# A change to a kernel

A Trainium2 kernel in Tile. Each change is traced through the code before it is run; then its result is given, and at the end why.

## The inputs

From the reference program:

~~~python
D_MODEL = 1024
BATCH = 1
SEQ = 256
DEPTH = 2
D_MIX = D_MODEL
SB_WIDTH = D_MIX // 2
CONV_WIDTH = D_MIX - SB_WIDTH
SB_HEAD_DIM = 64
SB_HEADS = SB_WIDTH // SB_HEAD_DIM
CONV_K = 3
Q_BLOCK = 128
D_FF = 7 * D_MODEL // 2
N_EXPERTS = 8
TOP_K = 2
D_PLE = 256
N_DENSE = (DEPTH + 1) // 2
N_MOE = DEPTH // 2
D_IN_PROJ = 3 * SB_WIDTH + 3 * CONV_WIDTH
EPS = 1e-6
kernel_name = "hybrid_stickbreak_shortconv_moe_ple"
_drawn_inputs = setup_inputs
def setup_inputs(seed: int = 0) -> dict:
    key = jax.random.key(seed)
    ks = jax.random.split(key, 24)
    def nrm(k, shape, scale):
        return jax.random.normal(k, shape, jnp.float32) * scale
    def gain(k, shape):
        return 1.0 + 0.02 * jax.random.normal(k, shape, jnp.float32)
    return {
        "x": nrm(ks[0], (BATCH, SEQ, D_MODEL), 1.0),
        "p": nrm(ks[1], (DEPTH, BATCH, SEQ, D_PLE), 1.0),
        "mix_norm_g": gain(ks[2], (DEPTH, D_MODEL)),
        "w_in": nrm(ks[3], (DEPTH, D_MODEL, D_IN_PROJ), D_MODEL ** -0.5),
        "q_norm_g": gain(ks[4], (DEPTH, SB_HEAD_DIM)),
        "k_norm_g": gain(ks[5], (DEPTH, SB_HEAD_DIM)),
        "conv_w": nrm(ks[6], (DEPTH, CONV_K, CONV_WIDTH), CONV_K ** -0.5),
        "conv_b": nrm(ks[7], (DEPTH, CONV_WIDTH), 0.02),
        "attn_out_g": gain(ks[8], (DEPTH, SB_WIDTH)),
        "conv_out_g": gain(ks[9], (DEPTH, CONV_WIDTH)),
        "w_o": nrm(ks[10], (DEPTH, D_MIX, D_MODEL), D_MIX ** -0.5),
        "ffn_norm_g": gain(ks[11], (DEPTH, D_MODEL)),
        "dense_w1": nrm(ks[12], (N_DENSE, D_MODEL, D_FF), D_MODEL ** -0.5),
        "dense_w3": nrm(ks[13], (N_DENSE, D_MODEL, D_FF), D_MODEL ** -0.5),
        "dense_w2": nrm(ks[14], (N_DENSE, D_FF, D_MODEL), D_FF ** -0.5),
        "router_w": nrm(ks[15], (N_MOE, D_MODEL, N_EXPERTS), D_MODEL ** -0.5),
        "moe_w1": nrm(ks[16], (N_MOE, N_EXPERTS, D_MODEL, D_FF), D_MODEL ** -0.5),
        "moe_w3": nrm(ks[17], (N_MOE, N_EXPERTS, D_MODEL, D_FF), D_MODEL ** -0.5),
        "moe_w2": nrm(ks[18], (N_MOE, N_EXPERTS, D_FF, D_MODEL), D_FF ** -0.5),
        "ple_norm_g": gain(ks[19], (DEPTH, D_MODEL)),
        "ple_gate_w": nrm(ks[20], (DEPTH, D_MODEL, D_MODEL), D_MODEL ** -0.5),
        "ple_proj_w": nrm(ks[21], (DEPTH, D_PLE, D_MODEL), D_PLE ** -0.5),
    }
def setup_inputs(seed=0):
    import zlib
    import numpy as np
    out = dict(_drawn_inputs(seed))
    spreads = {}
    factors = {'q_norm_g': 3.925,
     'k_norm_g': 7.594,
     'attn_out_g': 2.98,
     'conv_out_g': 2.71,
     'ple_norm_g': 29.512,
     'ffn_norm_g': 3.111}
    for name, (base, spread) in spreads.items():
        noise = np.random.default_rng([zlib.crc32(name.encode()), seed]).standard_normal(out[name].shape)
        drawn = base * np.exp(spread * noise) if base else spread * noise
        out[name] = __import__('jax').numpy.asarray(drawn.astype(out[name].dtype))
    for name, factor in factors.items():
        out[name] = (out[name] * factor).astype(out[name].dtype)
    return out
~~~

## The kernel

This version passes the check below. Parts that the changes do not touch are left out, as marked.

~~~python
from contextlib import ExitStack
import concourse.bass as bass
import concourse.tile as tile
from concourse import mybir
from concourse._compat import with_exitstack
F32 = mybir.dt.float32
BF16 = mybir.dt.bfloat16
F32R = mybir.dt.float32r
I32 = mybir.dt.int32
AF = mybir.ActivationFunctionType
ALU = mybir.AluOpType
AX = mybir.AxisListType
PSUM = bass.MemoryType.PSUM
P = 128
D = 1024
S = 256
NT = S // P
KD = D // P
NE = 8
# ... lines 20 to 25 stand in the diff
C_W, C_B = 64, 88
G_Q, G_K = 96, 98
ROUTER = 100
NPAR = 164
C_ID, C_LT, C_GT, C_ONE, C_IOTA, C_E = 0, 128, 256, 384, 512, 640
NCONST = 704
@with_exitstack
def trunk(ctx: ExitStack, tc: tile.TileContext, a, out):
    nc = tc.nc
    pool = lambda name, bufs=1, **k: ctx.enter_context(tc.tile_pool(name=name, bufs=bufs, **k))
    const = pool("const")
    state = pool("state")
    rawp = pool("rawp", 9)
    wp = pool("wp", 3)
    xp = pool("xp", 2)
    small = pool("small", 2)
    junkp = pool("junkp", 1)
    acc = pool("acc", 4, space=PSUM)
    mm = pool("mm", 2, space=PSUM)
    tp = pool("tp", 2, space=PSUM)
    par = const.tile([P, NPAR], F32, name="par")
    nc.scalar.dma_start(par, a["par"])
    cst = const.tile([P, NCONST], F32, name="cst")
    ident = cst[:, C_ID:C_ID + P]
    lt = cst[:, C_LT:C_LT + P]
    gt = cst[:, C_GT:C_GT + P]
    ones = cst[:, C_ONE:C_ONE + P]
    iota = cst[:, C_IOTA:C_IOTA + P]
    elow = cst[:, C_E:C_E + 64].rearrange("p (e f) -> p e f", f=NE)
    mhalf = const.tile([P, 8], F32, name="mhalf")
    nc.vector.memset(mhalf, -0.5)
    gqk = const.tile([P, 2], F32, name="gqk")
    nc.vector.scalar_tensor_tensor(gqk, par[:, G_Q:G_Q + 2], 0.125, par[:, G_K:G_K + 2],
                                   op0=ALU.mult, op1=ALU.mult)
    h = [state.tile([P, D], F32, name=f"h{t}") for t in range(NT)]
    def load(src, w=2048):
# ... lines 62 to 70 stand in the diff
        for i in range(pieces):
            cs = slice(i * n, (i + 1) * n)
# ... lines 73 to 81 stand in the diff
        nc.tensor.matmul(ps, lh, rh, start=False, stop=stop)
    def rstd(dst, ss, n):
        ms = small.tile(list(ss.shape), F32, tag="ms", name="ms")
        nc.vector.tensor_scalar(ms, ss, 1.0 / n, EPS, op0=ALU.mult, op1=ALU.add)
        nc.gpsimd.tensor_tensor(dst, ms, mhalf[:, 0:ss.shape[-1]], op=ALU.pow)
    class TokenRstd:
        def __init__(self):
            self.ss = small.tile([P, 2, NT], F32, tag="ss", name="ss")
            self.r = None
        def part(self, n):
            for t in range(NT):
                junk = junkp.tile([P, 512], BF16, tag="junk", name="junk")
                nc.scalar.activation(junk, h[t][:, n * 512:(n + 1) * 512], AF.Square,
                                     accum_out=self.ss[:, n, t:t + 1])
        def done(self):
            nc.vector.tensor_add(self.ss[:, 0, :], self.ss[:, 0, :], self.ss[:, 1, :])
            self.r = small.tile([P, NT], F32, tag="r", name="r")
            rstd(self.r, self.ss[:, 0, :], D)
    def scaled_split(dh, dl, src, g):
        nc.scalar.activation(dh, src, AF.Identity, scale=g)
        nc.vector.scalar_tensor_tensor(dl, src, g, dh.bitcast(F32), op0=ALU.mult, op1=ALU.subtract)
    def x_tiles():
        return (xp.tile([P, KD, S], F32R, tag="xh", name="xh"),
                xp.tile([P, KD, S], F32R, tag="xl", name="xl"))
    class Transposed:
        def __init__(self, g0):
            self.g0 = g0
            self.h, self.l = x_tiles()
            self.rs = TokenRstd()
        def step(self, k, pl=tp, tag="t"):
            pt = pl.tile([P, 512], F32, tag=tag, name="pt")
            for t in range(NT):
                for kk in range(2):
                    nc.tensor.transpose(pt[:, kk * S + t * P:kk * S + (t + 1) * P],
                                        h[t][:, (k + kk) * P:(k + kk + 1) * P], ident)
            for kk in range(2):
                scaled_split(self.h[:, k + kk, :], self.l[:, k + kk, :], pt[:, kk * S:(kk + 1) * S],
                             par[:, self.g0 + k + kk:self.g0 + k + kk + 1])
        def rest(self):
            self.step(4)
            self.step(6)
            self.rs.part(0)
            self.rs.part(1)
            self.rs.done()
    def run(chunks, between=()):
        between = dict(between)
        for i, c in enumerate(chunks):
# ... lines 129 to 140 stand in the diff
            ts = slice(t * P, (t + 1) * P)
# ... lines 142 to 151 stand in the diff
    def banks(name, pl=acc, tag="acc"):
# ... lines 153 to 173 stand in the diff
            qT, kT = qk[:, 0], qk[:, 1]
            v = a1.tile([P, NT, 512], F32, tag="v", name="v")
            qn = {}
            def tokens_in():
                for t in range(NT):
                    nc.sync.dma_start(h[t], a["x"][t])
                rs.part(0)
                rs.part(1)
                rs.done()
                nc.sync.dma_start(cst, a["cst"])
            def qkv_done(j):
                def done(t, ps):
                    rt = rs.r[:, t:t + 1]
                    if j == 2:
                        nc.scalar.activation(v[:, t, :], ps, AF.Identity, scale=rt)
                        return
                    sq = a1.tile([P, 512], F32, tag="sq", name="sq")
                    nc.scalar.activation(sq, ps, AF.Square, scale=rt)
                    s8 = small.tile([P, NH], F32, tag="s8", name="s8")
                    nc.vector.reduce_sum(s8, sq.rearrange("p (a d) -> p a d", d=DH), axis=AX.X)
                    r8 = small.tile([P, NH], F32, tag="r8", name="r8")
                    rstd(r8, s8, DH)
                    nc.vector.tensor_scalar(r8, r8, rt, None, op0=ALU.mult)
                    n = ap.tile([P, 512], F32, tag="qn", name="qn")
                    nc.vector.tensor_mul(n.rearrange("p (a d) -> p a d", d=DH),
                                         ps.rearrange("p (a d) -> p a d", d=DH),
                                         r8.rearrange("p (a o) -> p a o", o=1).broadcast_to([P, NH, DH]))
                    qn[j, t] = n
                return done
# ... lines 203 to 216 left out
            def spread():
# ... lines 218 to 222 left out
                nc.scalar.copy(rbc, prb[:, 0:S])
                nc.scalar.activation(r2bc, prb[:, 0:S], AF.Square)
            mh, ml = x_tiles()
            sqs = [a1.tile([P, S], F32, tag=f"sqs{i}", name="sqs") for i in range(2)]
            def mixed(i, k, src):
                gcol = (G_ATT, G_CONV)[i] + l * 4 + k
                scaled_split(mh[:, i * 4 + k, :], ml[:, i * 4 + k, :], src, par[:, gcol:gcol + 1])
                if k == 0:
                    nc.scalar.activation(sqs[i], src, AF.Square)
                else:
                    sq = ap.tile([P, S], F32, tag="sqk", name="sqk")
                    nc.scalar.activation(sq, src, AF.Square)
# ... lines 235 to 237 left out
            def scores(i):
                hp, hs = i // 2, slice(i % 2 * DH, (i % 2 + 1) * DH)
# ... lines 240 to 259 left out
                nc.vector.tensor_sub(lb, lb, later[:, 0:384])
                w = ap.tile([P, 3, P], F32, tag="tt", name="w", bufs=4)
                nc.scalar.activation(w.rearrange("p c q -> p (c q)"), lb, AF.Exp)
                nc.gpsimd.tensor_mul(w[:, 0:3:2, :], w[:, 0:3:2, :], mask)
                hd[i] = w
            def values(i):
                hp, hs = i // 2, slice(i % 2 * DH, (i % 2 + 1) * DH)
                w = hd.pop(i)
                if i % 2 == 0:
                    hd["po"] = tp.tile([P, 512], F32, tag="t", name="po")
                po = hd["po"]
                hc = slice(i * DH, (i + 1) * DH)
                nc.tensor.matmul(po[hs, 0:S], v[:, 0, hc], w.rearrange("p c q -> p (c q)")[:, 0:S],
                                 start=True, stop=False)
                nc.tensor.matmul(po[hs, P:S], v[:, 1, hc], w[:, 2, :], start=False, stop=True)
                if i % 2 == 1:
                    mixed(0, hp, po[:, 0:S])
            g = a1.tile([P, 4, S + 2], F32, tag="g", name="g")
            nc.vector.memset(g[:, :, 0:2], 0.0)
# ... lines 279 to 285 stand in the diff
                for k in range(KD):
                    mm3(ps[:, 0:S], wh[:, k, ms], wl[:, k, ms], xh[:, k, :], xl[:, k, :],
                        start=(k == 0), stop=(k == KD - 1))
                if j == 0:
                    nc.vector.tensor_mul(g[:, c, 2:], ps[:, 0:S], r2bc)
                elif j == 1:
                    nc.vector.tensor_mul(g[:, c, 2:], ps[:, 0:S], g[:, c, 2:])
                else:
                    bs = a1.tile([P, S], F32, tag="bs", name="bs")
                    nc.vector.tensor_mul(bs, ps[:, 0:S], rbc)
                    cv = ap.tile([P, S], F32, tag="cv", name="cv")
                    tap = lambda i: par[:, C_W + l * 12 + i * 4 + c:C_W + l * 12 + i * 4 + c + 1]
                    nc.vector.tensor_scalar(cv, g[:, c, 2:], tap(2), par[:, C_B + l * 4 + c:C_B + l * 4 + c + 1],
                                            op0=ALU.mult, op1=ALU.add)
                    for i in (1, 0):
                        nc.vector.scalar_tensor_tensor(cv, g[:, c, i:i + S], tap(i), cv,
                                                       op0=ALU.mult, op1=ALU.add)
                    nc.vector.tensor_mul(cv, cv, bs)
                    mixed(1, c, cv)
            chunks = []
# ... lines 306 to 313 stand in the diff
                    chunks.append(lambda j=j, c=c: conv_chunk(j, c))
            if l:
                put(0, xt.rest)
            else:
                put(1, tokens_in)
            put(5, head_T(0, 0))
            put(6, head_T(0, 1))
            put(8, spread)
            put(9, head_T(1, 0))
            put(10, head_T(1, 1))
            for i in range(NH):
                put(11 + i + 4, lambda i=i: values(i))
                put(11 + i + 2, lambda i=i: weigh(i))
                put(11 + i, lambda i=i: scores(i))
            put(8, lambda: tc.keep_in_program_order(nc.scalar.preload_act_table_set("natural_log_exp_and_others")))
            run(chunks, between)
            rm = [None, None]
            wait = []
            def part_rstd(i):
                pss_ = tp.tile([P, 512], F32, tag="t", name="pss")
                for t in range(NT):
                    nc.tensor.matmul(pss_[:, t:t + 1], sqs[i][:, t * P:(t + 1) * P], ones[:, 0:1],
                                     start=True, stop=True)
                rm[i] = small.tile([P, NT], F32, tag=f"rm{i}", name="rm")
                rstd(rm[i], pss_[:, 0:NT], 512)
                while wait:
                    wait.pop(0)()
            def out_done(i, n):
                def done(t, ps):
                    def add():
                        hn = h[t][:, n * 512:(n + 1) * 512]
                        nc.vector.scalar_tensor_tensor(hn, ps, rm[i][:, t:t + 1], hn, op0=ALU.mult, op1=ALU.add)
                    if rm[i] is None:
                        wait.append(add)
# ... lines 348 to 354 stand in the diff
            c2(); c3()
            part_rstd(1)
            c4(); c5()
            nxt = after()
            c6()
            nxt.step(0)
            c7()
            nxt.step(2)
            return nxt
    def hidden_T(m, fp):
        pt = tp.tile([P, 512], F32, tag="t", name="pt")
        for c in range(4):
            nc.tensor.transpose(pt[:, c * P:(c + 1) * P], m[:, c * P:(c + 1) * P], ident)
        th = fp.tile([P, 4, P], F32R, tag="th", name="th")
        tl = fp.tile([P, 4, P], F32R, tag="tl", name="tl")
        pv = pt.rearrange("p (c q) -> p c q", q=P)
        nc.scalar.copy(th, pv)
        nc.vector.tensor_sub(tl, pv, th.bitcast(F32))
        return th, tl
    def dense(l, xt):
        with tc.tile_pool(name="ffn", bufs=4) as fp:
# ... lines 376 to 382 stand in the diff
                        if accs[t][n] is None:
                            accs[t][n] = acc.tile([P, 512], F32, tag="acc", name="y")
                        th, tl = hts[t]
                        for c in range(2):
                            mm3(accs[t][n], th[:, hf * 2 + c, :], tl[:, hf * 2 + c, :],
                                wh[:, c, ns], wl[:, c, ns],
                                start=(b == 0 and hf == 0 and c == 0),
                                stop=(b == NB - 1 and hf == 1 and c == 1))
            prev = None
            for b in range(NB):
                ss = {}
                ms = {}
                def gate_done(t, ps):
                    ss[t] = fp.tile([P, 512], F32, tag="s", name="s")
                    nc.scalar.activation(ss[t], ps, AF.Silu, scale=xt.rs.r[:, t:t + 1])
                def up_done(t, ps):
# ... lines 399 to 406 stand in the diff
                    nxt = [hidden_T(ms[0], fp)]
                    down(b - 1, 1, prev)
                    nxt.append(hidden_T(ms[1], fp))
                    prev = nxt
                else:
                    prev = [hidden_T(ms[t], fp) for t in range(NT)]
            down(NB - 1, 0, prev)
            down(NB - 1, 1, prev)
            for n in range(2):
                for t in range(NT):
                    hn = h[t][:, n * 512:(n + 1) * 512]
                    nc.vector.tensor_add(hn, hn, accs[t][n])
    class Route:
        def __init__(self, l):
            self.l = l
            self.rs = TokenRstd()
            self.hh = rawp.tile([P, NT, D], F32R, tag="raw", name="hh")
            self.hl = rawp.tile([P, NT, D], F32R, tag="raw", name="hl")
            self.hT = xp.tile([P, KD, S], F32, tag="xh", name="hT")
            self.lg = [mm.tile([P, 512], F32, tag="mm", name="plg") for _ in range(NT)]
            self.rg = const.tile([P, KD, NE], F32, tag="rg", name="rg")
            nc.vector.tensor_mul(self.rg, par[:, ROUTER:ROUTER + 64].rearrange("p (k e) -> p k e", e=NE),
                                 par[:, G_FFN + l * 8:G_FFN + l * 8 + 8]
                                 .rearrange("p (k o) -> p k o", o=1).broadcast_to([P, KD, NE]))
# ... lines 431 to 433 left out
        def half(self, n, t):
# ... lines 435 to 437 left out
            ts = slice(t * P, (t + 1) * P)
            nc.scalar.copy(self.hT[:, n * 4:n * 4 + 2, ts], pt[:, 0:2, :])
# ... lines 440 to 442 left out
        def logits(self, n, t):
            for k in range(n * 4, n * 4 + 4):
                nc.tensor.matmul(self.lg[t][:, 0:NE], self.hT[:, k, t * P:(t + 1) * P], self.rg[:, k, :],
                                 start=(k == 0), stop=(k == KD - 1))
        def parts(self, n):
            cs = slice(n * 512, (n + 1) * 512)
            for t in range(NT):
                nc.scalar.copy(self.hh[:, t, cs], h[t][:, cs])
                nc.vector.tensor_sub(self.hl[:, t, cs], h[t][:, cs], self.hh[:, t, cs].bitcast(F32))
        def choose(self, fill, mp, rp):
            self.mp, self.rp = mp, rp
            sh4 = [P, NT, NE, NE]
            lg = rp.tile([P, NT, NE], F32, tag="lg", name="lg")
            for t in range(NT):
                nc.vector.tensor_copy(lg[:, t, :], self.lg[t][:, 0:NE])
# ... lines 458 to 467 left out
            rank = rp.tile([P, NT, NE], F32, tag="rank", name="rank")
            nc.vector.reduce_sum(rank, big, axis=AX.X)
            sel = mp.tile([P, NT, NE], F32, tag="sel", name="sel")
            selb = rp.tile([P, NT, NE], BF16, tag="selb", name="selb")
            nc.vector.tensor_single_scalar(selb, rank, 1.5, op=ALU.is_lt)
            nc.vector.tensor_single_scalar(sel, rank, 1.5, op=ALU.is_lt)
            pp = tp.tile([P, 512], F32, tag="t", name="ppos")
            ltb, oneb = self.bits[:, 0, :], self.bits[:, 1, :]
            fill[0]()
            nc.tensor.matmul(pp[:, 0:8], ltb, selb[:, 0, :], start=True, stop=True)
            nc.tensor.matmul(pp[:, 8:16], ltb, selb[:, 1, :], start=True, stop=False)
            nc.tensor.matmul(pp[:, 8:16], oneb, selb[:, 0, :], start=False, stop=True)
            nc.tensor.matmul(pp[:, 16:24], oneb, selb[:, 0, :], start=True, stop=False)
            nc.tensor.matmul(pp[:, 16:24], oneb, selb[:, 1, :], start=False, stop=True)
            pos = mp.tile([P, NT, NE], F32, tag="pos", name="pos")
            nc.vector.tensor_copy(pos.rearrange("p t e -> p (t e)"), pp[:, 0:16])
            self.sel, self.pos, self.lgs, self.cnts = sel, pos, lg, pp
            fill[1]()
        def gates(self):
            mp, rp, r, lg = self.mp, self.rp, self.rs.r, self.lgs
            bc = lambda c: c.rearrange("p (t o) -> p t o", o=1).broadcast_to([P, NT, NE])
            self.r = mp.tile([P, NT], F32, tag="rk", name="rk")
# ... lines 490 to 493 left out
            gate = mp.tile([P, NT, NE], F32, tag="gate", name="gate")
# ... lines 495 to 503 left out
            self.cnt = mp.tile([P, 1], I32, tag="cnt", name="cnt")
            nc.vector.tensor_copy(self.cnt, cmax)
            self.gate = gate
    class Gather:
        def __init__(self, rt, pos, es, mp):
            self.rt, self.n, self.mp = rt, len(es), mp
            self.sl = mp.tile([P, NT, self.n, P], F32R, tag="sl", name="sl")
            for t in range(NT):
                for i, e in enumerate(es):
# ... lines 513 to 515 left out
        def step(self, k):
            w = self.n * P
            pt = tp.tile([P, 512], F32, tag="t", name="pg")
            for kk in range(2):
                i = 0
                for t in range(NT):
                    for src in (self.rt.hl, self.rt.hh):
                        nc.tensor.matmul(pt[:, kk * S:kk * S + w], src[:, t, (k + kk) * P:(k + kk + 1) * P],
                                         self.sl[:, t, :, :].rearrange("p i s -> p (i s)"),
                                         start=(i == 0), stop=(i == 2 * NT - 1))
                        i += 1
            for kk in range(2):
                gc = G_FFN + self.rt.l * 8 + k + kk
                scaled_split(self.h[:, k + kk, 0:w], self.l[:, k + kk, 0:w], pt[:, kk * S:kk * S + w],
                             par[:, gc:gc + 1])
        def slots(self, i):
            pt = tp.tile([P, 512], F32, tag="t", name="psl")
            sl = [self.sl[:, t, i, :].bitcast(F32) for t in range(NT)]
            for t in range(NT):
                nc.tensor.transpose(pt[:, t * P:(t + 1) * P], sl[t], ident)
            for t in range(NT):
                nc.tensor.matmul(pt[:, S:S + 1], sl[t], self.rt.r[:, t:t + 1], start=(t == 0), stop=(t == NT - 1))
            slT = self.mp.tile([P, S], F32R, tag="slT", name="slT")
            rk = self.mp.tile([P, 1], F32, tag="rslot", name="rslot")
            nc.vector.tensor_copy(rk, pt[:, S:S + 1])
            nc.vector.tensor_copy(slT, pt[:, 0:S])
            return slT, rk
    def expert_up(ws, b, g, i, rk, fp):
        ts = slice(i * P, (i + 1) * P)
        st = {}
# ... lines 546 to 552 stand in the diff
                    start=(kk == 0), stop=(kk == KD - 1))
            if hf == 1:
                if j == 0:
                    st["s"] = fp.tile([P, 512], F32, tag="s", name="s")
                    nc.scalar.activation(st["s"], st[0], AF.Silu, scale=rk())
                else:
                    st["m"] = fp.tile([P, 512], F32, tag="m", name="m")
                    nc.vector.scalar_tensor_tensor(st["m"], st[1], rk(), st["s"], op0=ALU.mult, op1=ALU.mult)
        return [lambda j=j, hf=hf: chunk(j, hf) for j in range(2) for hf in range(2)], st
    def expert_down(w2, b, ht, ys):
        def chunk(hf):
# ... lines 564 to 570 stand in the diff
                    mm3(ys[n], th[:, hf * 2 + c, :], tl[:, hf * 2 + c, :], wh[:, c, ns], wl[:, c, ns],
                        start=(b == 0 and hf == 0 and c == 0), stop=(b == NB - 1 and hf == 1 and c == 1))
        return [lambda: chunk(0), lambda: chunk(1)]
    def y_split(ys, y, n):
        if not y:
            t = rawp.tile([P, 2, D], F32R, tag="raw", name="y")
            y.extend((t[:, 0], t[:, 1]))
        ns = slice(n * 512, (n + 1) * 512)
        nc.scalar.copy(y[0][:, ns], ys[n])
        nc.vector.tensor_sub(y[1][:, ns], ys[n], y[0][:, ns].bitcast(F32))
    def combine(y, slT, gcol, n):
        ns = slice(n * 512, (n + 1) * 512)
        for t in range(NT):
            pc = tp.tile([P, 512], F32, tag="t", name="pc")
            nc.tensor.matmul(pc, slT[:, t * P:(t + 1) * P], y[1][:, ns], start=True, stop=False)
            nc.tensor.matmul(pc, slT[:, t * P:(t + 1) * P], y[0][:, ns], start=False, stop=True)
            nc.vector.scalar_tensor_tensor(h[t][:, ns], pc, gcol(t), h[t][:, ns], op0=ALU.mult, op1=ALU.add)
    class Moe:
        def __init__(self, rt, m1, mp):
            self.rt, self.m1, self.mp = rt, m1, mp
        def main(self, fill):
            mp, rt = self.mp, self.rt
            col = lambda e: slice(e, e + 1)
# ... lines 594 to 597 left out
            rt.logits(1, 0)
            rt.logits(1, 1)
            rt.parts(1)
            rt.choose(fill[0:2], self.m1, self.m1)
            make = lambda p: Gather(rt, rt.pos, [col(2 * p), col(2 * p + 1)], mp)
            g = {0: make(0)}
            fill[2]()
            g[0].step(0)
            g[0].step(2)
            fill[3]()
            g[0].step(4)
            g[0].step(6)
            rt.rs.part(0)
            rt.rs.part(1)
            rt.rs.done()
            rt.gates()
            ys = {e: [] for e in range(NE)}
            yp = {e: [] for e in range(NE)}
            ht = None
            sT = {}
# ... lines 618 to 627 stand in the diff
                    up[1]()
                    if b == 1 and e:
                        combine(yp[e - 1], sT[e - 1][0], gcol, 0)
                    up[2]()
                    if b == 1 and e:
                        combine(yp[e - 1], sT[e - 1][0], gcol, 1)
                    up[3]()
                    if e % 2 == 1 and e < NE - 1:
                        if b == 2:
                            g[e // 2 + 1] = make(e // 2 + 1)
                        if 3 <= b < 7:
                            g[e // 2 + 1].step((b - 3) * 2)
                    if dn:
                        dn[0]()
                    ht = hidden_T(st["m"], mp)
                    if dn:
                        dn[1]()
                        if pb == NB - 1:
# ... lines 646 to 653 stand in the diff
                combine(yp[e], sT[e][0], lambda t: rt.gate[:, t, col(e)], n)
        def over(self):
            rt, mp = self.rt, self.mp
            pos2 = self.m1.tile([P, NT, NE], F32, tag="pos2", name="pos2")
            nc.vector.tensor_single_scalar(pos2, rt.pos, float(-P), op=ALU.add)
            with tc.For_i(0, NE, 1) as e:
                ce = bass.ds(e, 1)
                g = Gather(rt, pos2, [ce], mp)
                for k in range(0, KD, 2):
                    g.step(k)
                slT, rk = g.slots(0)
                ys, y = [], []
                w = lambda name: (lambda b, hf: a[name][ce, b, hf].rearrange("o p n -> (o p) n"))
                for b in range(NB):
                    up, st = expert_up([w("m_w1"), w("m_w3")], b, g, 0, lambda: rk, mp)
                    run(up)
                    run(expert_down(w("m_w2"), b, hidden_T(st["m"], mp), ys))
                for n in range(2):
                    y_split(ys, y, n)
                    combine(y, slT, lambda t: rt.gate[:, t, ce], n)
    def embedding(l, pp_):
        pp = pp_.tile([P, NT, D], F32, tag="pp", name="pp")
# ... lines 676 to 684 stand in the diff
            ns = slice(n * 512, (n + 1) * 512)
            ps = acc.tile([P, 512], F32, tag="acc", name="ppp")
            for k in range(2):
# ... lines 688 to 694 stand in the diff
                    cs = slice(n * 512 + c * S, n * 512 + (c + 1) * S)
                    sg = p2.tile([P, S], F32, tag="sg", name="sg")
                    nc.scalar.activation(sg, ps[:, c * S:(c + 1) * S], AF.Sigmoid, scale=xt.rs.r[:, t:t + 1])
                    nc.vector.tensor_mul(sg, sg, pp[:, t, cs])
                    if l == 0:
                        nc.vector.tensor_add(h[t][:, cs], h[t][:, cs], sg)
                    else:
                        nc.vector.tensor_add(sg, sg, h[t][:, cs])
                        nc.sync.dma_start(out[t][:, cs], sg)
# ... lines 704 to 710 stand in the diff
            def make():
                res["x"] = nxt()
                res["x"].step(0)
            between[6] = [make]
# ... lines 715 to 721 stand in the diff
            prep, pp = embedding(0, pp_)
            prep[0]()
            prep[1]()
            xt = Transposed(G_PLE)
            xt.step(0)
            prep[2]()
            xt.step(2)
            prep[3]()
            mix = gated_embedding(0, pp, xt, p2, lambda: Transposed(G_MIX + 8))
        rt = mixer(1, mix, lambda: Route(1))
        rt.parts(0)
        with tc.tile_pool(name="moe1", bufs=1) as m1, tc.tile_pool(name="moe2", bufs=2) as mp, \
# ... lines 734 to 752 stand in the diff
    c = np.ascontiguousarray
    def rows(w, kb, nb):
        lead = w.shape[:-2]
        k, n = w.shape[-2:]
        w = w.reshape(*lead, k // (kb * P), kb, P, n // nb, nb)
        i = len(lead)
        w = w.transpose(*range(i), i + 3, i, i + 2, i + 1, i + 4)
        return c(w.reshape(*lead, n // nb, k // (kb * P), P, kb * nb))
    def down(w):
        lead = w.shape[:-2]
        w = w.reshape(*lead, NB, 2, 2, P, D)
        i = len(lead)
        return c(w.transpose(*range(i), i, i + 1, i + 3, i + 2, i + 4).reshape(*lead, NB, 2, P, 2 * D))
    w_in = np.empty((2, 6, 2, P, 2048), np.float32)
    w_in[:, 0:3] = rows(f["w_in"][:, :, 0:1536], 4, 512)
    w_in[:, 3:6] = rows(f["w_in"][:, :, 1536:], 8, 256).reshape(2, 3, 2, P, 2048)
    par = np.empty((P, NPAR), np.float32)
    col = lambda g, n: g.reshape(2, n, P).transpose(2, 0, 1).reshape(P, 2 * n)
    par[:, G_MIX:G_MIX + 16] = col(f["mix_norm_g"], 8)
# ... lines 772 to 779 left out
    par[:, ROUTER:ROUTER + 64] = f["router_w"][0].reshape(8, P, NE).transpose(1, 0, 2).reshape(P, 64)
# ... lines 781 to 787 left out
    e = np.arange(NE)
    cst[:, C_E:C_E + 64] = (e[None, :] < e[:, None]).reshape(1, 64)
    return {
        "x": c(f["x"].reshape(NT, P, D)),
        "xT": c(f["x"].reshape(S, KD, P).transpose(2, 1, 0)),
        "pT": c(f["p"].reshape(2, S, 2, P).transpose(0, 3, 2, 1)),
        "par": par,
        "cst": cst,
        "w_in": w_in,
        "w_o": rows(f["w_o"], 4, 512),
        "w_g": rows(f["ple_gate_w"], 4, 512),
        "w_p": c(f["ple_proj_w"].reshape(2, 2, P, D).transpose(0, 2, 1, 3).reshape(2, P, 2 * D)),
        "d_w1": rows(f["dense_w1"][0], 4, 512),
        "d_w3": rows(f["dense_w3"][0], 4, 512),
        "d_w2": down(f["dense_w2"][0]),
        "m_w1": rows(f["moe_w1"][0], 4, 512),
        "m_w3": rows(f["moe_w3"][0], 4, 512),
        "m_w2": down(f["moe_w2"][0]),
    }
def kernel(**inputs):
# ... lines 808 to 812 left out
    aps = {n: nc.dram_tensor(n, v.shape, mybir.dt.from_np(v.dtype), kind="ExternalInput").ap()
           for n, v in arrays.items()}
    out = nc.dram_tensor("out", (NT, P, D), F32, kind="ExternalOutput").ap()
# ... lines 816 to 818 left out
    return r.results[0]["out"].reshape(1, S, D)
~~~

## The check

Each version is built for the chip and then run in the instruction-level simulator with its race detector on. The run must end, and the outputs must be finite and agree with the reference within bounds. A version can fail by a data race, a semaphore race, a deadlock, NaN or inf, wrong values, a read of memory that it has not written, or a refusal by the build. The simulator fills memory that was never written with NaN and refuses most reads of bytes that still belong to an earlier tile. Tile gives a tile its slot at its first write; tiles of one tag take their slots in the order in which the code first writes them, while other ready work may be reordered; a deadlock over slots is found when the kernel is built.

## Change 1, to the kernel above

~~~diff
--- before.py
+++ after.py
@@ -20,6 +20,7 @@
 NH = 8
 DH = 64
 NB = 7
+AHEAD = 3
 EPS = 1e-6
 G_MIX, G_FFN, G_PLE = 0, 16, 32
 G_ATT, G_CONV = 48, 56
@@ -62,9 +63,7 @@
         raw = rawp.tile([P, w], F32, tag="raw", name="raw")
         nc.sync.dma_start(raw, src)
         return raw
-    grain = [4]
-    def split(raw, w=2048, pieces=None):
-        pieces = grain[0] if pieces is None else pieces
+    def split(raw, w=2048, pieces=1):
         wh = wp.tile([P, w], F32R, tag="wh", name="wh")
         wl = wp.tile([P, w], F32R, tag="wl", name="wl")
         n = w // pieces
@@ -73,9 +72,48 @@
             nc.scalar.copy(wh[:, cs], raw[:, cs])
             nc.vector.tensor_sub(wl[:, cs], raw[:, cs], wh[:, cs].bitcast(F32))
         return wh, wl
-    def weights(src, n, raw=None):
-        wh, wl = split(load(src) if raw is None else raw)
-        return wh.rearrange("p (k n) -> p k n", n=n), wl.rearrange("p (k n) -> p k n", n=n)
+    plan = []
+    for l in range(2):
+        plan += [(a["w_in"][l, j, hf], 512 if j < 3 else S) for j in range(6) for hf in range(2)]
+        plan += [(a["w_o"][l, n, i], 512) for i in range(2) for n in range(2)]
+        emb = [(a["pT"][l].rearrange("p k s -> p (k s)"), S), (a["w_p"][l], D)]
+        if l == 1:
+            plan += emb
+        for e in range(1 if l == 0 else NE):
+            up = [a[n] if l == 0 else a[n][e] for n in (("d_w1", "d_w3") if l == 0 else ("m_w1", "m_w3"))]
+            dn = a["d_w2"] if l == 0 else a["m_w2"][e]
+            plan += [[(w[b, hf], 512) for w in up for hf in range(2)] + [(dn[b, hf], D) for hf in range(2)]
+                     for b in range(NB)]
+        if l == 0:
+            plan += emb
+        plan += [(a["w_g"][l, n, hf], 512) for n in range(2) for hf in range(2)]
+    flat = []
+    late = []
+    for i, x in enumerate(plan):
+        if isinstance(x, list):
+            flat += x[:4] + late
+            late = x[4:]
+            if i + 1 == len(plan) or not isinstance(plan[i + 1], list):
+                flat += late
+                late = []
+        else:
+            flat.append(x)
+    plan = flat
+    ready = []
+    used = [0]
+    def prepare(upto):
+        while len(ready) < min(upto, len(plan)):
+            src, n = plan[len(ready)]
+            w = src.shape[-1]
+            ready.append([x.rearrange("p (k n) -> p k n", n=n) for x in split(load(src, w), w)])
+    def weights(src=None, n=None):
+        if src is not None:
+            return [x.rearrange("p (k n) -> p k n", n=n) for x in split(load(src))]
+        i = used[0]
+        used[0] += 1
+        prepare(i + AHEAD)
+        w, ready[i] = ready[i], None
+        return w
     def mm3(ps, lh, ll, rh, rl, start, stop):
         nc.tensor.matmul(ps, ll, rh, start=start, stop=False)
         nc.tensor.matmul(ps, lh, rl, start=False, stop=False)
@@ -129,12 +167,12 @@
             c()
             for f in between.get(i, ()):
                 f()
-    def gemm_tokens(xh, xl, srcs, k0s, pss, done=None, raw=None):
+    def gemm_tokens(xh, xl, k0s, pss, done, srcs=None):
         chunks = []
         held = {}
         def chunk(i, t):
             if t == 0:
-                held[i] = weights(srcs[i], 512, raw if i == 0 else None)
+                held[i] = weights(*((srcs[i], 512) if srcs is not None else ()))
             if i == 0 and t == 0:
                 held["ps"] = pss()
             wh, wl = held[i]
@@ -142,10 +180,10 @@
             for k in range(4):
                 kk = k0s[i] + k
                 mm3(held["ps"][t], xh[:, kk, ts], xl[:, kk, ts], wh[:, k, :], wl[:, k, :],
-                    start=(i == 0 and k == 0), stop=(i == len(srcs) - 1 and k == 3))
-            if i == len(srcs) - 1 and done is not None:
+                    start=(i == 0 and k == 0), stop=(i == len(k0s) - 1 and k == 3))
+            if i == len(k0s) - 1:
                 done(t, held["ps"][t])
-        for i in range(len(srcs)):
+        for i in range(len(k0s)):
             for t in range(NT):
                 chunks.append(lambda i=i, t=t: chunk(i, t))
         return chunks
@@ -153,21 +191,25 @@
         return lambda: [pl.tile([P, 512], F32, tag=tag, name=name) for _ in range(NT)]
     def mixer(l, xt, after):
         with tc.tile_pool(name="att", bufs=2) as ap, tc.tile_pool(name="att1", bufs=1) as a1:
-            first = None
             if l == 0:
                 xh, xl = x_tiles()
                 rs = TokenRstd()
-                first = rawp.tile([P, 2048], F32, tag="raw", name="raw")
+                raw = rawp.tile([P, 4, 512], F32, tag="raw", name="raw")
+                xr = rawp.tile([P, KD, S], F32, tag="raw", name="xr")
+                wh = wp.tile([P, 4, 512], F32R, tag="wh", name="wh")
+                wl = wp.tile([P, 4, 512], F32R, tag="wl", name="wl")
+                ready.append((wh, wl))
+                src = plan[0][0].rearrange("p (k n) -> p k n", n=512)
                 nc.sync.dma_start(par, a["par"])
-                xr = rawp.tile([P, KD, S], F32, tag="raw", name="xr")
-                for i in range(2):
-                    ks = slice(i * 2, i * 2 + 2)
-                    nc.sync.dma_start(xr[:, ks, :], a["xT"][:, ks, :])
-                    cs = slice(i * 1024, (i + 1) * 1024)
-                    nc.sync.dma_start(first[:, cs], a["w_in"][0, 0, 0][:, cs])
+                for k in range(0, 4, 2):
+                    nc.sync.dma_start(xr[:, k:k + 2, :], a["xT"][:, k:k + 2, :])
+                    nc.sync.dma_start(raw[:, k:k + 2, :], src[:, k:k + 2, :])
                 nc.sync.dma_start(xr[:, 4:8, :], a["xT"][:, 4:8, :])
                 for k in range(KD):
                     scaled_split(xh[:, k, :], xl[:, k, :], xr[:, k, :], par[:, G_MIX + k:G_MIX + k + 1])
+                    if k < 4:
+                        nc.scalar.copy(wh[:, k, :], raw[:, k, :])
+                        nc.vector.tensor_sub(wl[:, k, :], raw[:, k, :], wh[:, k, :].bitcast(F32))
             else:
                 xh, xl, rs = xt.h, xt.l, xt.rs
             qk = rawp.tile([P, 2, 4, S], F32, tag="raw", name="qk")
@@ -279,7 +321,7 @@
             held = {}
             def conv_chunk(j, c):
                 if c % 2 == 0:
-                    held["w"] = weights(a["w_in"][l, 3 + j, c // 2], S)
+                    held["w"] = weights()
                 wh, wl = held["w"]
                 ps = mm.tile([P, 512], F32, tag="mm", name="pu")
                 ms = slice(c % 2 * P, (c % 2 + 1) * P)
@@ -306,8 +348,7 @@
             between = {}
             put = lambda i, f: between.setdefault(i, []).append(f)
             for j in range(3):
-                cs = gemm_tokens(xh, xl, [a["w_in"][l, j, 0], a["w_in"][l, j, 1]], (0, 4), banks("pj"), qkv_done(j),
-                                 first if j == 0 else None)
+                cs = gemm_tokens(xh, xl, (0, 4), banks("pj"), qkv_done(j))
                 chunks += cs
             for j in range(3):
                 for c in range(4):
@@ -348,7 +389,7 @@
                     else:
                         add()
                 return done
-            part = lambda i, n: gemm_tokens(mh, ml, [a["w_o"][l, n, i]], (i * 4,), banks("po"), out_done(i, n))
+            part = lambda i, n: gemm_tokens(mh, ml, (i * 4,), banks("po"), out_done(i, n))
             (c0, c1), (c2, c3), (c4, c5), (c6, c7) = part(0, 0), part(0, 1), part(1, 0), part(1, 1)
             c0(); c1()
             part_rstd(0)
@@ -376,7 +417,7 @@
             xh, xl = xt.h, xt.l
             accs = [[None] * 2 for _ in range(NT)]
             def down(b, hf, hts):
-                wh, wl = weights(a["d_w2"][b, hf], D)
+                wh, wl = weights()
                 for n in range(2):
                     ns = slice(n * 512, (n + 1) * 512)
                     for t in range(NT):
@@ -399,8 +440,8 @@
                     ms[t] = fp.tile([P, 512], F32, tag="m", name="m")
                     nc.vector.scalar_tensor_tensor(ms[t], ps, xt.rs.r[:, t:t + 1], ss[t],
                                                    op0=ALU.mult, op1=ALU.mult)
-                c1 = gemm_tokens(xh, xl, [a["d_w1"][b, 0], a["d_w1"][b, 1]], (0, 4), banks("p1", mm, "mm"), gate_done)
-                c3 = gemm_tokens(xh, xl, [a["d_w3"][b, 0], a["d_w3"][b, 1]], (0, 4), banks("p3", mm, "mm"), up_done)
+                c1 = gemm_tokens(xh, xl, (0, 4), banks("p1", mm, "mm"), gate_done)
+                c3 = gemm_tokens(xh, xl, (0, 4), banks("p3", mm, "mm"), up_done)
                 run(c1 + c3, {0: [xt.rest]} if b == 0 else ())
                 if prev is not None:
                     down(b - 1, 0, prev)
@@ -546,7 +587,7 @@
         def chunk(j, hf):
             if hf == 0:
                 st[j] = mm.tile([P, 512], F32, tag="mm", name="pe")
-            wh, wl = weights(ws[j](b, hf), 512)
+            wh, wl = weights(*((ws[j](b, hf), 512) if ws else ()))
             for k in range(4):
                 kk = hf * 4 + k
                 mm3(st[j], g.h[:, kk, ts], g.l[:, kk, ts], wh[:, k, :], wl[:, k, :],
@@ -564,7 +605,7 @@
             if b == 0 and hf == 0:
                 ys.extend(acc.tile([P, 512], F32, tag="acc", name="y") for _ in range(2))
             th, tl = ht
-            wh, wl = weights(w2(b, hf), D)
+            wh, wl = weights(*((w2(b, hf), D) if w2 else ()))
             for n in range(2):
                 ns = slice(n * 512, (n + 1) * 512)
                 for c in range(2):
@@ -618,10 +659,9 @@
             for e in range(NE):
                 gcol = lambda t, e=e - 1: rt.gate[:, t, col(e)]
                 for b in range(NB):
-                    ws = [lambda b, hf, n=n: a[n][e, b, hf] for n in ("m_w1", "m_w3")]
-                    up, st = expert_up(ws, b, g[e // 2], e % 2, lambda: sT[e][1], mp)
+                    up, st = expert_up(None, b, g[e // 2], e % 2, lambda: sT[e][1], mp)
                     pe_, pb = (e, b - 1) if b else (e - 1, NB - 1)
-                    dn = expert_down(lambda b, hf: a["m_w2"][pe_, b, hf], pb, ht, ys[pe_]) if pe_ >= 0 else ()
+                    dn = expert_down(None, pb, ht, ys[pe_]) if pe_ >= 0 else ()
                     up[0]()
                     if b == 0:
                         sT[e] = g[e // 2].slots(e % 2)
@@ -646,8 +686,7 @@
                             y_split(ys[pe_], yp[pe_], 0)
                             y_split(ys[pe_], yp[pe_], 1)
             e = NE - 1
-            dn = expert_down(lambda b, hf: a["m_w2"][e, b, hf], NB - 1, ht, ys[e])
-            grain[0] = 4
+            dn = expert_down(None, NB - 1, ht, ys[e])
             run(dn)
             for n in range(2):
                 y_split(ys[e], yp[e], n)
@@ -676,9 +715,8 @@
         st = {}
         def go(t, n):
             if not st:
-                st["p"] = [w.rearrange("p (k n) -> p k n", n=S)
-                           for w in split(load(a["pT"][l].rearrange("p k s -> p (k s)"), 2 * S), 2 * S, 1)]
-                st["w"] = weights(a["w_p"][l], D)
+                st["p"] = weights()
+                st["w"] = weights()
             ph, pl = st["p"]
             wh, wl = st["w"]
             ts = slice(t * P, (t + 1) * P)
@@ -688,7 +726,7 @@
                 mm3(ps, ph[:, k, ts], pl[:, k, ts], wh[:, k, ns], wl[:, k, ns], start=(k == 0), stop=(k == 1))
             nc.scalar.copy(pp[:, t, ns], ps)
         return [lambda t=t, n=n: go(t, n) for t in range(NT) for n in range(2)], pp
-    def gated_embedding(l, pp, xt, p2, nxt=None):
+    def gated_embedding(l, pp, xt, p2, nxt=None, src=None):
         def done(n):
             def f(t, ps):
                 for c in range(2):
@@ -704,7 +742,7 @@
             return f
         c = []
         for n in range(2):
-            c += gemm_tokens(xt.h, xt.l, [a["w_g"][l, n, 0], a["w_g"][l, n, 1]], (0, 4), banks("pgate"), done(n))
+            c += gemm_tokens(xt.h, xt.l, (0, 4), banks("pgate"), done(n), None if src is None else [src[n, 0], src[n, 1]])
         between = {0: [xt.rest]}
         res = {}
         if nxt is not None:
@@ -715,7 +753,7 @@
             between[7] = [lambda: res["x"].step(2)]
         run(c, between)
         return res.get("x")
-    with tc.manual_schedule(engines={mybir.EngineType.PE}):
+    with tc.manual_schedule(engines={mybir.EngineType.PE, mybir.EngineType.Activation, mybir.EngineType.DVE}):
         ffn = mixer(0, None, lambda: Transposed(G_FFN))
         dense(0, ffn)
         with tc.tile_pool(name="ple", bufs=1) as pp_, tc.tile_pool(name="ple2", bufs=4) as p2:
@@ -734,19 +772,17 @@
                 tc.tile_pool(name="ple2", bufs=4) as p2:
             prep, pp = embedding(1, m1)
             moe = Moe(rt, m1, mp)
-            grain[0] = 1
             moe.main(prep)
-            def last():
+            def last(src=None):
                 xt = Transposed(G_PLE + 8)
                 xt.step(0)
                 xt.step(2)
-                gated_embedding(1, pp, xt, p2)
+                gated_embedding(1, pp, xt, p2, None, src)
             n = nc.values_load(rt.cnt[0:1, 0:1], min_val=0, max_val=S)
             last()
             with tc.If(n > P):
-                grain[0] = 1
                 moe.over()
-                last()
+                last(a["w_g"][1])
 def _layout(inp):
     import numpy as np
     f = {k: np.asarray(v) for k, v in inp.items()}
~~~

### Trace

1. The diff, hunk by hunk.
- `AHEAD = 3`.
- `split`: `pieces=1`, `grain` removed; tags `wh`, `wl` in `wp` (3 slots each).
- New `plan`, `prepare`, `weights()`: chunks i+1 and i+2 are loaded (tag `raw`, 9 slots) and split before chunk i is used.
- `gemm_tokens`: sources come from the plan unless `srcs` is given.
- `mixer` l=0: chunk 0 is split by hand into `wh`, `wl` and put in `ready`.
- `conv_chunk`, `part`, `dense`, `expert_up`, `expert_down`, `embedding`: call `weights()` without a source.
- `gated_embedding`, `last`: optional `src`, used inside `tc.If`.
- `manual_schedule` now covers Activation and DVE besides PE.

2. Does the plan order match the calls in layer 0?
- Mixer: three gemms of two halves take `w_in[0,j,hf]`, j<3, n=512 (indices 0-5). `conv_chunk` at c=0,2 takes j=3..5, n=S (6-11).
- `part(0,0), part(0,1), part(1,0), part(1,1)` need `w_o[l,n,i]` with i outer, as the plan lists (12-15).
- Dense: flattening gives up(0), up(1), down(0), up(2), down(1) … up(6), down(5), down(6). The code runs `c1 + c3`, then `down(b - 1, 0)`, `down(b - 1, 1)`, and finally `down(NB - 1, …)`. Indices 16-57.
- `pT`, `w_p` are 58, 59; `w_g[0]` is 60-63, n outer.

Each consumer receives the source it named before the change.

3. Layer 1.
- Mixer 64-79, `pT` 80, `w_p` 81. `fill[0]()` in `choose` precedes the first expert.
- The 56 expert lists are consecutive, so `late` carries down(e,6) past up(e+1,0), matching `pe_, pb = (e - 1, NB - 1)`.
- 336 chunks give 82-417, `w_g[1]` 418-421. The first `last()` consumes these, with `prepare` capped by `len(plan)`.
- Inside the `If`, `over` and `last(a["w_g"][1])` both pass sources, so `ready[422]` is never indexed.

4. Shapes. `pT[l]` rearranged is [128, 512], so `load(src, 512)` and n=256 give [128, 2, 256]. `w_p[l]` gives [128, 2, 1024]. Tag sizes stay at 2048 fp32, so no pool grows. The prologue `raw` gets k=0..3 from two DMAs, and each k is split by the same copy and subtract as `split`. Chunk 0 is fully written before c0.

5. Slots of `wh`/`wl`. `weights()` for index i prepares up to i+2, so i, i+1, i+2 fill all three slots, and the split of i+2 needs chunk i-1 released. Are all matmuls on chunk i-1 traced before the call for i?
- `gemm_tokens`: chunk (i, t=0), (i, t=1), then the next call. Yes.
- `conv_chunk`: c, c+1 share a chunk, and the next call is at c+2. Yes.
- `down`, `expert_up`, `expert_down`: the call and its matmuls sit in one function. Yes.
- `embedding` calls twice in a row and keeps both across four `go` steps. This one is open.

6. Layer 0 embedding, first `go`.
- `down(6,0)` uses 56 and prepares 58. `down(6,1)` uses 57 and prepares 59.
- `st["p"] = weights()`: i=58, `prepare(61)` splits 60 into the slot of 57, whose readers are all traced earlier. Slots now hold 58, 59, 60.
- `st["w"] = weights()`: i=59, `prepare(62)` splits 61. No slot is free.
- 58 and 59 are read by the `mm3` calls of `go(0,0)`, `go(0,1)`, `go(1,0)`, `go(1,1)`, all traced after this point. 60 is read by the gate gemm, later still.
- So `nc.scalar.copy(wh…)` and `nc.vector.tensor_sub(wl…)` of chunk 61 wait at least for the matmuls of `prep[3]`.

7. Do the matmuls of `prep[3]` depend on Activation or DVE work traced after that split? PE order is prep0, prep1, transposes of `xt.step(0)`, prep2, transposes of `xt.step(2)`, prep3.
- `acc` (4 slots): the four `ppp` tiles reuse the slots of `accs`, freed by the `tensor_add` lines ending `dense`, traced before the split. The `nc.scalar.copy(pp…)` evacuations are not needed by prep3.
- `tp` (2 slots): step(0) and step(2) take the slots of the last two `hidden_T` tiles, already read. `h` comes from the same earlier adds.
- Chunks 58 and 59 were split during `dense`.

PE runs through prep3 unaided, 58 is released, and the split of 61 goes ahead. Then the `pp` copies, `scaled_split` and the gate gemm follow. This is a stall, with no cycle.

8. Layer 1 embedding, same pattern.
- c6 uses 79 and prepares 81. `fill[0]` calls i=80, splitting 82 into the slot of 79, then i=81, splitting 83.
- Slots hold 80, 81, 82. The split of 83 needs 80 or 81 released, which happens after the matmuls of `fill[3]`. 82 is the first expert's chunk, later still.
- The split of 83 is traced inside `fill[0]()`, after `selb`, `sel` and before `tensor_copy(pos…)`.
- PE order: fill0, the five `pp` matmuls, fill1, fill2, `g[0].step(0)`, `g[0].step(2)`, fill3.

9. What does `g[0].step(0)` need?
- Its matmuls read `self.sl`, made in `make(0)` from `rt.pos`. The lines writing `sl` are left out, so their engine is not known, but `pos` is passed in for them.
- `pos` is written by `nc.vector.tensor_copy(pos…, pp[:, 0:16])`, on DVE behind the `tensor_sub` of chunk 83.
- A second path uses printed lines only. `tp` has two slots: `ppos` holds one until that `pos` copy (and `gates`, through `self.cnts`). step(0) takes the other. step(2) needs a slot freed by the `scaled_split` of step(0) or by the readers of `ppos`.
- All of those are Activation and DVE instructions traced after the split of 83.

10. The cycle. The copy and subtract of 83 wait for a `wh`/`wl` slot. The slot waits for fill3 on PE. Fill3 stands behind step(2) in PE's fixed order. Step(2) waits for `scaled_split`, which stands behind the split of 83 on Activation and DVE. The passing code left those two engines free to reorder, and it also did not prefetch. The change puts both under `manual_schedule`, as PE was. The Trainium skill, page "PSUM — Partial Sum Buffer", states that the ScalarE and VectorE queues are strict FIFO; with the order on the two engines also fixed by `manual_schedule`, a blocked split holds everything behind it. The Trainium skill does not say how `manual_schedule` orders work; the reading is trace order, as its use for PE suggests. The cycle closes.

11. Remaining places.
- `raw` slots: in the mixer `qk` stays live, and in the experts `hh`, `hl` and at most one `y` tile, out of 9. Loaded chunks are freed by their own split, which leaves room.
- Mixer order: the splits at i=1.. wait only on earlier matmuls. `wait.append(add)` is flushed in `part_rstd(0)` before c2, and `part_rstd(1)` precedes c4.
- `nc.sync.dma_start(par…)` is unchanged.
- Dense and expert loops hold exactly i, i+1, i+2 with i-1 finished, as step 5 found.

12. Weighing. Plan order, shapes and space agree with the consumers, so wrong values are not expected. The layer 0 embedding only stalls. The layer 1 embedding asks for a fourth `wh`/`wl` slot whose release lies behind work queued after the request. That holds on every schedule keeping trace order on the three engines. The doubt left is whether the builder may still move a slot-blocked split. The forecast is a slot deadlock found at build time, before anything runs.

Verdict before the run: it deadlocks (chance of passing: 6 in 100).

### Result

The version deadlocked.

~~~text
DeadlockException: Deadlock detected!
Tile wh_4125 (needed by I-4127, InstTensorCopy from kernel.py::72) is waiting for a slot of tag 'wh' (without tag= or offset=, a tile's tag is its name) of pool 'wp' (bufs=3); all of that tag's slots are held by wh_3960, wh_4005, wh_4119.
Tile raw_4393 (needed by I-4394, InstDMACopy from kernel.py::64) is waiting for a slot of tag 'raw' (without tag= or offset=, a tile's tag is its name) of pool 'rawp' (bufs=9); all of that tag's slots are held by hh_3993, hl_3994, raw_4123, raw_4258, raw_4285, raw_4306, raw_4324, raw_4354, raw_4372.
If the tiles on a line above must be live at the same time, raise bufs= for their tag or give some of them another tag.
  line 852, in kernel: with tile.TileContext(nc) as tc:
~~~

## Trying a fix

Steps 8 and 10 found this fault. `wh_4125` is chunk 83; the holders `wh_3960`, `wh_4005` and `wh_4119` are chunks 80, 81 and 82 in `wp`'s three slots. The `raw` line only follows. The second call in `embedding` must not look past the chunk already prepared.

~~~diff
--- before.py
+++ after.py
@@ -107,10 +107,10 @@
             w = src.shape[-1]
             ready.append([x.rearrange("p (k n) -> p k n", n=n) for x in split(load(src, w), w)])
-    def weights(src=None, n=None):
+    def weights(src=None, n=None, ahead=AHEAD):
         if src is not None:
             return [x.rearrange("p (k n) -> p k n", n=n) for x in split(load(src))]
         i = used[0]
         used[0] += 1
-        prepare(i + AHEAD)
+        prepare(i + ahead)
         w, ready[i] = ready[i], None
         return w
@@ -717,5 +717,5 @@
             if not st:
                 st["p"] = weights()
-                st["w"] = weights()
+                st["w"] = weights(ahead=AHEAD - 1)
             ph, pl = st["p"]
             wh, wl = st["w"]
~~~

Call 81 now prepares up to 82 only, so three chunks fill three slots. The next call, 82, comes after `fill[3]`, when 80 and 81 have had their last matmuls traced; it then splits 83 and 84. Layer 0 gets the same at 59 and 60. No pool grows and the plan order stays. The risk is a later fault in the expert loop, `over` or the `tc.If` under the wider `manual_schedule`, which the build had not reached. Chance of passing: 84 in 100.

The patched version passed the check.

The run confirms that the shorter look-ahead in `embedding` clears the deadlock and that the rest passes under the wider `manual_schedule`; the patched version was not run on a chip. It cures the fault. It gives up one chunk of look-ahead at calls 59 and 81, so calls 60 and 82 each split two chunks. In layer 0, where step 7 found only a stall, the shorter look-ahead was not tested alone. The printed code shows no other place that keeps two chunks.

## Why change 1 failed

The check says that a tile gets its slot at its first write, and the message shows the deciding rule: that write waits while all slots of the tag are held. A request for a further slot is harmless only if the release does not depend on work that the fixed engine order puts behind that request.

Before the change, `embedding` made the same two splits without look-ahead, so the pair took two of the three slots, and Activation and DVE were outside `manual_schedule`.

On a chip. The build stops while the instructions are being ordered, so no program exists and nothing reaches a chip.

The trace in hindsight. Steps 8 to 10 decided it, and they hold. The message settles step 12's doubt: the slot-blocked split was not moved out of the way, which supports step 10's reading of trace order under `manual_schedule`. Its tiles belong to layer 1, which is consistent with step 7's finding that layer 0 only stalls. Step 9's first path rested on the left-out `sl` lines; its `tp` path used printed ones. Step 11's room in `raw` holds only while splits proceed. The pass of the patched version supports steps 2 to 4 on plan order and shapes.

To carry over. When a change adds look-ahead on a pool tag, count live tiles plus prefetched tiles against `bufs` at every call site, above all where two fetched results are kept together. If the count exceeds `bufs` and the engines are in fixed order, check whether the last uses that would release a slot depend on, or stand in an engine's order behind, work traced after the blocked write.
